# A change to a kernel

A Trainium2 kernel in Tile. Each change is traced through the code before it is run; then its result is given, and at the end why.

## The inputs

From the reference program:

~~~python
D_MODEL = 1024
BATCH = 1
SEQ = 512
DEPTH = 2
DEC_BATCH = 8
DEC_SEQ = 4
PAST_LEN = 4096
PAGE_SIZE = 128
HEAD_DIM = 64
N_HEADS = D_MODEL // HEAD_DIM
N_KV_HEADS = 4
Q_PER_KV = N_HEADS // N_KV_HEADS
WINDOW = 128
BLOCK = 128
C_CONV = D_MODEL
CONV_K = 31
D_FF = 2816
D_Q = N_HEADS * HEAD_DIM
D_KV = N_KV_HEADS * HEAD_DIM
D_IN = D_Q + 2 * D_KV + 2 * C_CONV + 2 * D_MODEL
SPLITS = (D_Q, D_Q + D_KV, D_Q + 2 * D_KV, D_Q + 2 * D_KV + 2 * C_CONV)
ALPHA = (2 * DEPTH) ** 0.25
BETA = (8 * DEPTH) ** -0.25
LN_EPS = 1e-5
ATTN_SCALE = HEAD_DIM ** -0.5
NEG_INF = -1e30
kernel_name = "hybrid_swa_sink_conformer_conv_deepnorm_step"
_drawn_inputs = setup_inputs
def setup_inputs(seed: int = 0) -> dict:
    key = jax.random.key(seed)
    ks = jax.random.split(key, 32)
    f32 = jnp.float32
    def w(k, shape, fan_in, scale=1.0):
        return jax.random.normal(k, shape, f32) * (fan_in ** -0.5) * scale
    def gain(k, shape):
        return 1.0 + 0.01 * jax.random.normal(k, shape, f32)
    def bias(k, shape):
        return 0.01 * jax.random.normal(k, shape, f32)
    L = DEPTH
    return {
        "x_prompt": jax.random.normal(ks[0], (BATCH, SEQ, D_MODEL), f32),
        "x_sample": jax.random.normal(ks[1], (DEC_BATCH, DEC_SEQ, D_MODEL), f32),
        "cache_k": jax.random.normal(ks[2], (L, DEC_BATCH, WINDOW, N_KV_HEADS, HEAD_DIM), f32),
        "cache_v": jax.random.normal(ks[3], (L, DEC_BATCH, WINDOW, N_KV_HEADS, HEAD_DIM), f32),
        "state_conv": 0.5 * jax.random.normal(ks[4], (L, DEC_BATCH, CONV_K - 1, C_CONV), f32),
        "ffn1_up": w(ks[5], (L, D_MODEL, 2 * D_FF), D_MODEL),
        "ffn1_down": w(ks[6], (L, D_FF, D_MODEL), D_FF, BETA),
        "ln1_g": gain(ks[7], (L, D_MODEL)),
        "ln1_b": bias(ks[8], (L, D_MODEL)),
        "w_in": w(ks[9], (L, D_MODEL, D_IN), D_MODEL),
        "b_in": bias(ks[10], (L, D_IN)),
        "attn_sinks": 0.5 * jax.random.normal(ks[11], (L, N_HEADS), f32),
        "conv_dw_w": w(ks[12], (L, CONV_K, C_CONV), CONV_K),
        "conv_dw_b": bias(ks[13], (L, C_CONV)),
        "conv_ln_g": gain(ks[14], (L, C_CONV)),
        "conv_ln_b": bias(ks[15], (L, C_CONV)),
        "w_attn_out": w(ks[16], (L, D_Q, D_MODEL), D_Q),
        "w_conv_out": w(ks[17], (L, C_CONV, D_MODEL), C_CONV),
        "w_out": w(ks[18], (L, D_MODEL, D_MODEL), D_MODEL, BETA),
        "ln2_g": gain(ks[19], (L, D_MODEL)),
        "ln2_b": bias(ks[20], (L, D_MODEL)),
        "ffn2_up": w(ks[21], (L, D_MODEL, 2 * D_FF), D_MODEL),
        "ffn2_down": w(ks[22], (L, D_FF, D_MODEL), D_FF, BETA),
        "ln3_g": gain(ks[23], (L, D_MODEL)),
        "ln3_b": bias(ks[24], (L, D_MODEL)),
    }
def setup_inputs(seed=0):
    import zlib
    import numpy as np
    out = dict(_drawn_inputs(seed))
    spreads = {}
    factors = {'ln1_g': 4.092,
     'ln1_b': 3.926,
     'b_in': 5.143,
     'attn_sinks': 33.612,
     'conv_dw_b': 8.0,
     'conv_ln_g': 64.0,
     'conv_ln_b': 64.0,
     'ln2_g': 4.087,
     'ln2_b': 11.07,
     'ln3_g': 11.314,
     'ln3_b': 11.963}
    for name, (base, spread) in spreads.items():
        noise = np.random.default_rng([zlib.crc32(name.encode()), seed]).standard_normal(out[name].shape)
        drawn = base * np.exp(spread * noise) if base else spread * noise
        out[name] = __import__('jax').numpy.asarray(drawn.astype(out[name].dtype))
    for name, factor in factors.items():
        out[name] = (out[name] * factor).astype(out[name].dtype)
    return out
~~~

## The kernel

This version passes the check below. Parts that the changes do not touch are left out, as marked.

~~~python
from collections import deque
from contextlib import ExitStack
import numpy as np
import concourse.bass as bass
import concourse.tile as tile
from concourse import mybir
from concourse._compat import with_exitstack
from concourse.masks import make_identity
F32 = mybir.dt.float32
F32R = mybir.dt.float32r
BF16 = mybir.dt.bfloat16
I32 = mybir.dt.int32
AF = mybir.ActivationFunctionType
ALU = mybir.AluOpType
DM = 1024
SEQ = 512
DEPTH = 2
DB = 8
DS = 4
NS = DB * DS
NT = SEQ + NS
HT = NT // 2
HD = 64
NH = 16
NKV = 4
WIN = 128
KC = 31
DFF = 2816
DQ = NH * HD
DKV = NKV * HD
ALPHA = (2 * DEPTH) ** 0.25
EPS = 1e-5
BIG = 2.0 ** 110
O_K = DQ
O_V = DQ + DKV
O_U = DQ + 2 * DKV
O_UG = O_U + DM
O_GA = O_U + 2 * DM
O_GC = O_GA + DM
V_LN1G, V_LN1B, V_BIN, V_CB, V_CG, V_CBETA, V_LN2G, V_LN2B, V_LN3G, V_LN3B = (
    0, 8, 16, 60, 68, 76, 84, 92, 100, 108)
NVEC = 116
NKS = DB * WIN + NS
GROUPS = (3, 3, 3, 2)
QB = 4
QT = HT // QB
RS_SEED, RS_A, RS_B = 0x5F1FFFF9, 2.38924456, 0.703952253
SL = 7
SLOPES = (2.0 ** (-8.0 * np.arange(1, NH + 1) / NH)).astype(np.float32)
def shape_constants():
    import ml_dtypes
    r = np.arange(128)[:, None]
    c = np.arange(256)[None, :]
    dist = 128 + r - c
    nd = np.where((dist >= 0) & (dist <= WIN), -dist, -BIG).astype(np.float32)
    sb = np.full((128, NKS), -BIG, np.float32)
    p = np.arange(128)
    b, j = (p % NS) // DS, p % DS
    for q in range(128):
        for cc in range(WIN):
            if cc >= j[q]:
                sb[q, b[q] * WIN + cc] = -(WIN + j[q] - cc)
        for i in range(DS):
            if i <= j[q]:
                sb[q, DB * WIN + b[q] * DS + i] = -(j[q] - i)
    qs = np.zeros((128, 8), np.float32)
    ns = np.zeros((128, 4), np.float32)
    for u in range(2):
        for t in range(4):
            for par in range(2):
                s = np.float64(SLOPES[8 * u + 4 * par + t])
                qs[par * 64:(par + 1) * 64, 4 * u + t] = HD ** -0.5 / s
    for n in range(4):
        for t in range(4):
            ns[t * NS:(t + 1) * NS, n] = -SLOPES[4 * n + t]
    bf = ml_dtypes.bfloat16
    return {"c_nd": nd.astype(bf), "c_sb": sb.astype(bf), "c_qs": qs, "c_ns": ns}
class Ker:
    def __init__(self, ctx, tc, a):
        self.tc, self.nc, self.a = tc, tc.nc, a
        pool = lambda n, b, **k: ctx.enter_context(tc.tile_pool(name=n, bufs=b, **k))
        self.cp = pool("cp", 1)
        self.wp = pool("wp", 2)
        self.fp = pool("fp", 6)
        self.sp = pool("sp", 4)
        self.pp = pool("pp", 36)
        self.mp = pool("mp", 4)
        self.ps2 = pool("ps2", 3, space=bass.MemoryType.PSUM)
        self.ps1 = pool("ps1", 2, space=bass.MemoryType.PSUM)
        self.n = 0
        self.bg = deque()
        self.te = self.tv = 0.0
        self.later = deque()
        self.last = {}
    def nm(self, s):
        self.n += 1
        return f"{s}{self.n}"
    def pair(self, dt=F32):
        return self.pp.tile([128, 2, NT], dt, tag="pair", name=self.nm("pr"))
    def f1(self, dt=F32, shape=None):
        return self.fp.tile(shape or [128, 2, HT], dt, tag="f1", name=self.nm("f"))
    def st(self, dt=F32):
        return self.sp.tile([128, HT], dt, tag="st", name=self.nm("st"))
    def att(self, shape, dt=F32):
        return self.pp.tile(shape, dt, tag="pair", name=self.nm("at"))
    def sm(self, dt=F32):
        return self.mp.tile([128, 4], dt, tag="sm", name=self.nm("sm"))
    def p2(self, shape=None):
        return self.ps2.tile(shape or [128, 2, 512], F32, tag="ps2", name=self.nm("pa"))
    def p1(self, shape=None):
        return self.ps1.tile(shape or [128, 512], F32, tag="ps1", name=self.nm("pb"))
    def pump(self, k=None):
        while self.bg and (self.tv + 1.2 <= self.te if k is None else k > 0):
            self.bg.popleft()()
            self.tv += 1.2
            k = None if k is None else k - 1
    def plan(self):
        a, out = self.a, []
        def std(key, w, c0, r0=0, kk=8):
            def load(dst, w=w):
                src = w[r0:r0 + kk * 128, c0:c0 + 256].rearrange("(k p) c -> p k c", p=128)
                return self.nc.sync.dma_start(dst, src)
            out.append((key, kk, load))
        def qpiece(key, w, u, t0):
            def load(dst):
                d = dst.rearrange("p k (t b e) -> p k t b e", t=2, b=2)
                for tt in range(2):
                    src = w[:, 512 * u + 64 * (t0 + tt):512 * u + 512].rearrange("(k p) c -> p k c", p=128)
                    for ab in range(2):
                        self.nc.sync.dma_start(d[:, :, tt, ab, :], src[:, :, 256 * ab:256 * ab + 64])
            out.append((key, 8, load))
        def opiece(key, w, c0):
            def load(dst):
                for ab in range(2):
                    src = w[:, c0:c0 + 256].rearrange("(u b t e) c -> e b u t c", u=2, b=2, t=4)
                    for u in range(2):
                        self.nc.sync.dma_start(dst[64 * ab:64 * ab + 64, 4 * u:4 * u + 4, :], src[:, ab, u])
            out.append((key, 8, load))
        def ffn(l, f):
            up, dn = a[f + "_up"][l], a[f + "_down"][l]
            for key in self.ffn_order():
                if key[0] == "dn":
                    g, p = key[1:]
                    std((l, f) + key, dn, p * 256, r0=g * 768, kk=2 * GROUPS[g])
                else:
                    std((l, f) + key, up, (DFF if key[0] == "u" else 0) + key[1] * 256)
# ... lines 147 to 166 left out
    def ffn_order(self):
        o = []
        for g, n in enumerate(GROUPS):
            for i in range(n):
                o += [("a", 3 * g + i), ("u", 3 * g + i)]
                if i == 0 and g > 0:
                    o += [("dn", g - 1, p) for p in range(4)]
        o += [("dn", len(GROUPS) - 1, p) for p in range(4)]
        return o
    def mix_order(self):
        o = [("k", 0), ("ug", 0), ("ua", 0), ("v", 0), ("q", 0), ("q", 1), ("ug", 1), ("ua", 1),
             ("q", 2), ("q", 3), ("ug", 2), ("ua", 2), ("ug", 3), ("ua", 3)]
        for p in range(4):
            o += [("ga", p), ("ao", p)]
        for kind in ("gc", "co", "wo"):
            o += [(kind, p) for p in range(4)]
        return o
    def prep(self, pin=False, first=False):
# ... lines 185 to 187 left out
        raw = self.wp.tile([128, 8, 256], F32, tag="raw", name=self.nm("raw"))
# ... lines 189 to 192 left out
        for k in range(0, kk, 4):
            n = min(4, kk - k)
            src = raw[:, k:k + n, :]
            wh = self.pp.tile([128, 4, 256], F32R, tag="pair", name=self.nm("wh"))
            wl = self.pp.tile([128, 4, 256], F32R, tag="pair", name=self.nm("wl"))
# ... lines 198 to 203 left out
    def after(self, ins, key):
        if key in self.last:
            self.tc.add_manual_dep(
                ins.ins, self.last[key].ins.name,
                mybir.DependencyInfo(mybir.DependencyClass.NoSync, mybir.DependencyReason.DATA), reason=key)
    def ahead(self, n):
        while self.loaded < min(self.pi + n, len(self.pieces)):
            self.prep(True)
    def W(self, *key, la=2):
        while self.loaded < min(self.pi + la, len(self.pieces)):
            self.prep()
        k, ms, kk = self.ready.popleft()
        assert k == key, (k, key)
        self.pi += 1
        return ms, kk
    def unit(self, w, xs, hf):
        ms, kk = w
        ps = self.p2()
# ... lines 222 to 237 left out
    def split(self, hi, lo, src):
        ins = self.nc.scalar.copy(hi, src)
        self.nc.vector.tensor_tensor(lo, src, hi.bitcast(F32), op=ALU.subtract)
        return ins
    def ln_sum(self, acc, Y, hf, p):
        hs = slice(hf * HT, (hf + 1) * HT)
        if p:
            a = acc[0][:, :, hs]
            self.nc.vector.tensor_tensor(a, Y[0][:, :, hs] if p == 1 else a, Y[p][:, :, hs], op=ALU.add)
    def ln_fin(self, acc, Y, hf, emit):
# ... lines 248 to 265 left out
        def scale():
# ... lines 267 to 272 left out
            new = lambda: self.sp.tile([128, QB], F32, tag="nw", name=self.nm("nw"))[:QT]
# ... lines 274 to 300 left out
    def ln_out(self, X, l, vg, vb, func=AF.Identity):
        vec = self.vec[l]
        def emit(p, y, hs):
            xf = self.f1()
            for m in range(2):
                c = 2 * p + m
                self.nc.scalar.activation(xf[:, m], y[:, m, hs], func,
                                          scale=vec[:, vg + c:vg + c + 1], bias=vec[:, vb + c:vb + c + 1])
            xh, xl = X[p]
            self.split(xh[:, :, hs], xl[:, :, hs], xf)
        return emit
    def hl(self):
        return self.pair(F32R), self.pair(F32R)
    def residual(self, X):
        Y = []
        for xh, xl in X:
            y = self.pair()
            self.nc.scalar.mul(y, xh.bitcast(F32), ALPHA)
            self.nc.vector.scalar_tensor_tensor(y, xl.bitcast(F32), ALPHA, y, op0=ALU.mult, op1=ALU.add)
            Y.append(y)
        return Y
    def ffn(self, l, f, X, vg, vb, last):
        nc = self.nc
        H = {}
        Y = []
        def silu(w, hf):
            ps = self.unit(w, X, hf)
            sa = self.f1()
            self.last["up"] = nc.scalar.activation(sa, ps, AF.Silu)
            return sa
        def gated(w, h, hf, sa):
            hs = slice(hf * HT, (hf + 1) * HT)
            ps = self.unit(w, X, hf)
            nc.vector.tensor_tensor(sa, ps, sa, op=ALU.mult)
            self.split(h[0][:, :, hs], h[1][:, :, hs], sa)
        def new_h(g):
            h = self.hl()
            H.setdefault(g, []).append(h)
            return h
        def up(g, i):
            j = 3 * g + i
            w = self.W(l, f, "a", j, la=3 if j < 9 else 2)
            sa = [silu(w, hf) for hf in range(2)]
            w = self.W(l, f, "u", j, la=3 if j < 9 else 2)
            h = new_h(g)
            for hf in range(2):
                gated(w, h, hf, sa[hf])
        def up_first():
            ws = [self.W(l, f, k, j, la=4 - 2 * j - (k == "u")) for j in range(2) for k in ("a", "u")]
            hs = [new_h(0) for j in range(2)]
            for hf in range(2):
                for j in range(2):
                    gated(ws[2 * j + 1], hs[j], hf, silu(ws[2 * j], hf))
        def down_unit(w, g, p, hf):
            hs = slice(hf * HT, (hf + 1) * HT)
            ps = self.unit(w, H[g], hf)
            nc.vector.scalar_tensor_tensor(Y[p][:, :, hs], ps, 0.5, Y[p][:, :, hs], op0=ALU.mult, op1=ALU.add)
        def down(g):
            for p in range(4):
                w = self.W(l, f, "dn", g, p)
                for hf in range(2):
                    down_unit(w, g, p, hf)
            del H[g]
# ... lines 364 to 380 left out
        def pre(hf):
            sa = silu(wa, hf)
            if hf == 0:
                self.ahead(4)
                ws.extend(self.W(l, f, "dn", 3, p, la=1) for p in range(4))
            gated(wu, h, hf, sa)
            if hf == 1:
                self.ahead(2)
        return self.tail(lambda p, hf: down_unit(ws[p], 3, p, hf), 0, Y, None if last else X, l, vg, vb, pre)
    def flush(self):
        while self.later:
            self.later.popleft()()
    def tail(self, un, first, Y, XN, l, vg, vb, pre=None):
        emit = self.final_out(l, vg, vb) if XN is None else self.ln_out(XN, l, vg, vb)
        acc = self.pair(), self.pair()
# ... lines 396 to 417 left out
    def final_out(self, l, vg, vb):
        vec = self.vec[l]
        def emit(p, y, hs):
            for m in range(2):
                c = 2 * p + m
                self.nc.scalar.activation(y[:, m, hs], y[:, m, hs], AF.Identity,
                                          scale=vec[:, vg + c:vg + c + 1], bias=vec[:, vb + c:vb + c + 1])
        return emit
# ... lines 426 to 438 left out
    def setup(self):
        nc, a, cp = self.nc, self.a, self.cp
        t = lambda s, d, n: cp.tile(s, d, tag=n, name=n)
        self.ident = t([128, 128], F32, "ident")
        make_identity(nc, self.ident)
        self.ones = t([128, 128], F32, "ones")
        nc.vector.memset(self.ones, 1.0 / DM)
        X = [self.hl() for _ in range(4)]
        xin = []
        for b in range(5):
            n = 128 if b < 4 else NS
            xi = self.att([128, 8, 128])
            src = a["x_prompt"][0, b * 128:(b + 1) * 128, :] if b < 4 else \
                a["x_sample"].rearrange("b j d -> (b j) d")
            dma = nc.sync.dma_start(xi[:n].rearrange("p c d -> p (c d)"), src)
            if b:
                self.tc.keep_in_program_order(dma)
            xin.append(xi)
            if b == 2:
                self.prep(first=True)
        for b in range(5):
            n = 128 if b < 4 else NS
            ps = self.p2([128, 8, 128])
            for c in range(8):
                nc.tensor.transpose(ps[:, c, :n], xin[b][:n, c, :], self.ident[:n, :n])
            for p in range(4):
                xh, xl = X[p]
                sl = slice(b * 128, b * 128 + n)
                self.split(xh[:, :, sl], xl[:, :, sl], ps[:, 2 * p:2 * p + 2, :n])
        return X
    def setup2(self):
        nc, a, cp = self.nc, self.a, self.cp
        t = lambda s, d, n: cp.tile(s, d, tag=n, name=n)
        self.nd = t([128, 256], BF16, "nd")
        self.sb = t([128, NKS], BF16, "sb")
        self.qs = t([128, 8], F32, "qs")
        self.ns = t([128, 4], F32, "ns")
        for dst, s in ((self.nd, "c_nd"), (self.sb, "c_sb"), (self.qs, "c_qs"), (self.ns, "c_ns")):
            nc.gpsimd.dma_start(dst, a[s])
        self.vec, self.cw, self.nsk, self.nsks, self.bv = [], [], [], [], []
    def setup_layer(self, l):
        nc, a, cp = self.nc, self.a, self.cp
        t = lambda s, d, n: cp.tile(s, d, tag=n, name=self.nm(n))
        rows = self.f1(shape=[128, 128])
        for o, nme in ((V_LN1G, "ln1_g"), (V_LN1B, "ln1_b"), (V_CB, "conv_dw_b"), (V_CG, "conv_ln_g"),
                       (V_CBETA, "conv_ln_b"), (V_LN2G, "ln2_g"), (V_LN2B, "ln2_b"),
                       (V_LN3G, "ln3_g"), (V_LN3B, "ln3_b")):
            nc.gpsimd.dma_start(rows[o:o + 8, :], a[nme][l].rearrange("(c p) -> c p", p=128))
        bq = a["b_in"][l, 0:DQ].rearrange("(u b t e) -> b u t e", u=2, b=2, t=4)
        for ab in range(2):
            for u in range(2):
                o = V_BIN + 4 * u
                nc.gpsimd.dma_start(rows[o:o + 4, 64 * ab:64 * ab + 64], bq[ab, u])
        nc.gpsimd.dma_start(rows[V_BIN + 8:V_BIN + 44, :],
                            a["b_in"][l, DQ:].rearrange("(c p) -> c p", p=128))
        ps = self.p1()
        nc.tensor.transpose(ps[:, :NVEC], rows[:NVEC, :], self.ident[:NVEC, :NVEC])
        vec = t([128, NVEC], F32, f"vec{l}")
        nc.vector.tensor_copy(vec, ps[:, :NVEC])
        cw = t([128, KC * 8], F32, "cw")
        wr = a["conv_dw_w"][l].rearrange("k (c p) -> (k c) p", p=128)
        ps = self.p1()
        for h in range(2):
            rows = self.f1(shape=[128, 128])
            nc.gpsimd.dma_start(rows[:124, :], wr[124 * h:124 * h + 124, :])
            nc.tensor.transpose(ps[:, 124 * h:124 * h + 124], rows[:124, :], self.ident[:124, :124])
        self.after(nc.vector.tensor_copy(cw, ps[:, :248]), "cw")
        nsk = t([128, NH], F32, f"nsk{l}")
        nc.gpsimd.dma_start(nsk, a["attn_sinks"][l:l + 1, :].to_broadcast([128, NH]))
        nc.vector.tensor_scalar_mul(nsk, nsk, -1.0)
        nsks = t([128, 4], F32, f"nsks{l}")
        sk4 = a["attn_sinks"][l].rearrange("(n t) -> t n", t=4)
        for tt in range(4):
            nc.gpsimd.dma_start(nsks[tt * NS:(tt + 1) * NS, :], sk4[tt:tt + 1, :].to_broadcast([NS, 4]))
        nc.vector.tensor_scalar_mul(nsks, nsks, -1.0)
        bv = t([128, DKV], F32, "bv")
        self.after(nc.gpsimd.dma_start(bv, a["b_in"][l:l + 1, O_V:O_V + DKV].to_broadcast([128, DKV])), "bv")
        self.vec.append(vec)
        self.cw.append(cw)
        self.nsk.append(nsk)
        self.nsks.append(nsks)
        self.bv.append(bv)
    def shift_caches(self, l):
        nc, a = self.nc, self.a
        go = lambda dst, src: self.after(nc.gpsimd.dma_start(dst, src), "up")
        nk, nv, ncv = a["new_k_sample"], a["new_v_sample"], a["new_conv_sample"]
        go(nk[l, :, 0:WIN - DS].rearrange("b w h d -> b (w h d)"),
                            a["cache_k"][l, :, DS:WIN].rearrange("b w h d -> b (w h d)"))
        go(nv[l, :, 0:WIN - DS].rearrange("b w h d -> b (w h d)"),
                            a["cache_v"][l, :, DS:WIN].rearrange("b w h d -> b (w h d)"))
        go(ncv[l, :, 0:KC - 1 - DS].rearrange("b w c -> b (w c)"),
                            a["state_conv"][l, :, DS:KC - 1].rearrange("b w c -> b (w c)"))
    def mix(self, l, X):
        nc, a = self.nc, self.a
        vec, cw = self.vec[l], self.cw[l]
        bin_ = lambda c: vec[:, V_BIN + c:V_BIN + c + 1]
        sl = lambda hf: slice(hf * HT, (hf + 1) * HT)
        PB = SEQ - HT
        kf = self.cp.tile([128, 2, HT], F32, tag="kf", name=self.nm("kf"))
        kh, kl = self.hl()
        wk = self.W(l, "k", 0)
        def k_unit(hf):
            ps = self.unit(wk, X, hf)
            kk = kf if hf else self.f1()
            for m in range(2):
                nc.scalar.activation(kk[:, m], ps[:, m], AF.Identity, bias=bin_(8 + m))
            self.split(kh[:, :, sl(hf)], kl[:, :, sl(hf)], kk)
        U, C = {}, {}
        uo = self.cp.tile([128, 8, KC - 1 + NS], F32, tag="uo", name=self.nm("uo"))
        def glu(p):
            u = self.pp.tile([128, 2, KC - 1 + SEQ], F32, tag="pair", name=self.nm("u"))
            se = self.f1(shape=[128, 2, DB, KC - 1 + DS])
            sg = {}
            st = {}
            sn = self.f1(shape=[128, 2, 256])
            def state_load():
                nc.gpsimd.memset(u[:, :, 0:KC - 1], 0.0)
                rows = a["state_conv"][l, :, :, p * 256:(p + 1) * 256].rearrange("(g b) w c -> g (b w) c", g=2)
                for g in range(2):
                    nc.sync.dma_start(sn[:120, g, :], rows[g])
            def state():
                ps = self.p1()
                for m in range(2):
                    for g in range(2):
                        o = (2 * m + g) * 120
                        nc.tensor.transpose(ps[:, o:o + 120], sn[:120, g, m * 128:(m + 1) * 128],
                                            self.ident[:120, :120])
                nc.scalar.copy(se[:, :, :, 0:KC - 1],
                               ps[:, :480].rearrange("p (m b w) -> p m b w", m=2, b=DB))
            def g_unit(hf):
                if hf == 0:
                    state_load()
                    st["wg"] = self.W(l, "ug", p)
                ps = self.unit(st["wg"], X, hf)
                sg[hf] = self.f1()
                for m in range(2):
                    c = 20 + 2 * p + m
                    nc.scalar.activation(sg[hf][:, m], ps[:, m], AF.Sigmoid, bias=bin_(c))
# ... lines 577 to 603 left out
                def tap(k):
                    def go():
                        for m in range(2):
                            c = 2 * p + m
                            self.last["cw"] = nc.vector.scalar_tensor_tensor(
                                cc[:, m, 0:SEQ], u[:, m, k:k + SEQ], cw[:, 8 * k + c:8 * k + c + 1],
                                cc[:, m, 0:SEQ], op0=ALU.mult, op1=ALU.add)
                    return go
# ... lines 612 to 627 left out
        vx = self.cp.tile([128, 5, NKV, HD], F32, tag="vx", name=self.nm("vx"))
        def values():
            ms, _ = self.W(l, "v", 0)
            for b in range(5):
                n = 128 if b < 4 else NS
                ps = self.p1()
                ts = slice(b * 128, b * 128 + n)
                for k in range(8):
                    xh, xl = X[k // 2]
                    h, lo = xh[:, k % 2, ts], xl[:, k % 2, ts]
                    wh, wl = ms[k // 4][0][:, k % 4, :], ms[k // 4][1][:, k % 4, :]
                    nc.tensor.matmul(ps[:n, :DKV], lhsT=h, rhs=wh, start=k == 0, stop=False)
                    nc.tensor.matmul(ps[:n, :DKV], lhsT=lo, rhs=wh, start=False, stop=False)
                    nc.tensor.matmul(ps[:n, :DKV], lhsT=h, rhs=wl, start=False, stop=k == 7)
                self.te += 2.6
                self.tv += 1.0
                v = vx[:n, b].rearrange("p n e -> p (n e)")
                self.last["bv"] = nc.vector.tensor_tensor(v, ps[:n, :DKV], self.bv[l][:n], op=ALU.add)
                if b == 3:
                    nc.gpsimd.dma_start(a["new_v_prompt"][l, 0].rearrange("w h d -> w (h d)"), v)
                if b == 4:
                    nv = a["new_v_sample"][l, :, WIN - DS:].rearrange("b j h d -> b j (h d)")
                    for s in range(DB):
                        nc.gpsimd.dma_start(nv[s], v[s * DS:(s + 1) * DS, :])
        def key_out():
            ps = self.p1()
            ko = self.f1(shape=[128, 2, DKV])
            for u in range(2):
                nc.tensor.transpose(ps[:, u * 128:(u + 1) * 128], kf[:, u, PB - 128:PB], self.ident)
            for u in range(2):
                nc.tensor.transpose(ps[:NS, 256 + u * 128:256 + (u + 1) * 128], kf[:, u, PB:], self.ident)
            nc.scalar.copy(ko[:, 0], ps[:, 0:256])
            nc.scalar.copy(ko[:NS, 1], ps[:NS, 256:512])
            nc.gpsimd.dma_start(a["new_k_prompt"][l, 0].rearrange("w h d -> w (h d)"), ko[:, 0])
            nk = a["new_k_sample"][l, :, WIN - DS:].rearrange("b j h d -> b j (h d)")
            for s in range(DB):
                nc.gpsimd.dma_start(nk[s], ko[s * DS:(s + 1) * DS, 1])
        qb = self.cp.tile([128, 8], F32, tag="qb", name=self.nm("qb"))
        nc.vector.tensor_tensor(qb, vec[:, V_BIN:V_BIN + 8], self.qs, op=ALU.mult)
        Q = {}
        qsn = self.cp.tile([128, 2, 4, NS], F32, tag="qsn", name=self.nm("qsn"))
        def q_unit(i, hf):
            if hf == 0:
                Q[i] = self.hl() + (self.W(l, "q", i),)
            qh, ql, w = Q[i]
            ps = self.unit(w, X, hf)
            qf = self.f1()
            for m in range(2):
                c = 2 * i + m
                nc.scalar.activation(qf[:, m], ps[:, m], AF.Identity, scale=self.qs[:, c:c + 1], bias=qb[:, c:c + 1])
            self.split(qh[:, :, sl(hf)], ql[:, :, sl(hf)], qf)
            if hf == 1:
                nc.gpsimd.tensor_copy(qsn[:, i // 2, 2 * (i % 2):2 * (i % 2) + 2, :], qf[:, :, PB:])
        AT = {}
        def attn(u, par, b):
            box = {}
            return [lambda: a_score(u, par, b, box), lambda: a_turn(u, par, b, box), lambda: a_value(u, par, b, box)]
        def a_score(u, par, b, box):
            n = 2 * u + par
            pr = slice(64 * par, 64 * par + 64)
            if (u, 0) not in AT:
                AT[u, 0], AT[u, 1] = self.pair(), self.pair()
            s = self.p2([128, 4, 256])
            k0 = max(0, b - 1) * 128
            for t in range(4):
                qh, ql, _ = Q[2 * u + t // 2]
                qs_ = slice(b * 128, b * 128 + 128)
                lh, ll = qh[pr, t % 2, qs_], ql[pr, t % 2, qs_]
                rh, rl = kh[pr, u, k0:k0 + 256], kl[pr, u, k0:k0 + 256]
                nc.tensor.matmul(s[:, t, :], lhsT=lh, rhs=rh, start=t % 2 == 0, stop=False, skip_group_check=True)
                nc.tensor.matmul(s[:, t, :], lhsT=ll, rhs=rh, start=False, stop=False, skip_group_check=True)
                nc.tensor.matmul(s[:, t, :], lhsT=lh, rhs=rl, start=False, stop=True, skip_group_check=True)
            nk = 256 if b else 128
            P = self.att([128, 4, 257])
            negm, den = self.sm(), self.sm()
            nc.gpsimd.tensor_copy(P[:, :, nk:nk + 1], self.nsk[l][:, 4 * n:4 * n + 4].unsqueeze(2))
            for t in range(4):
                h = 4 * n + t
                nc.vector.tensor_tensor_reduce(
                    out=P[:, t, :nk], in0=s[:, t, :nk], in1=self.nd[:, 256 - nk:], scale=-float(SLOPES[h]),
                    scalar=self.nsk[l][:, h:h + 1], op0=ALU.add, op1=ALU.min, accum_out=negm[:, t:t + 1])
            for t in range(4):
                nc.scalar.activation(P[:, t, :nk + 1], P[:, t, :nk + 1], AF.Exp, scale=-1.0,
                                     bias=negm[:, t:t + 1], accum_out=den[:, t:t + 1])
            nc.vector.reciprocal(den, den)
            for t in range(4):
                nc.scalar.mul(P[:, t, :nk], P[:, t, :nk], den[:, t:t + 1])
            box["P"] = P
            self.te += 1.3
            self.tv += 1.5
        def a_turn(u, par, b, box):
            P, nb = box["P"], 2 if b else 1
            box["PT"] = []
            for kb in range(nb):
                pt = self.p1()
                for t in range(4):
                    nc.tensor.transpose(pt[:, t * 128:(t + 1) * 128], P[:, t, kb * 128:(kb + 1) * 128], self.ident)
                PT = self.att([128, 512])
                nc.scalar.copy(PT, pt)
                box["PT"].append(PT)
            self.te += 0.45 * nb
        def a_value(u, par, b, box):
            n, nb = 2 * u + par, 2 if b else 1
            pr = slice(64 * par, 64 * par + 64)
            po = self.p1()
            for kb in range(nb):
                PT = box["PT"][kb]
                vb = b - nb + 1 + kb
                nc.tensor.matmul(po[:HD], lhsT=vx[:, vb, n], rhs=PT, start=kb == 0, stop=kb == nb - 1)
            for i in range(2):
                nc.scalar.copy(AT[u, i][pr, :, b * 128:(b + 1) * 128],
                               po[:HD, 256 * i:256 * i + 256].rearrange("p (t q) -> p t q", t=2))
            self.te += 0.85 * nb
        KT, VC = {}, {}
        def s_load(u):
            kn = self.att([128, DB, 128])
            nc.sync.dma_start(kn, a["cache_k"][l].rearrange("b w h d -> w b (h d)")[:, :, u * 128:(u + 1) * 128])
            kt = self.att([128, NKS])
            ps = self.p2([128, 8, 128])
            for b in range(DB):
                nc.tensor.transpose(ps[:, b, :], kn[:, b, :], self.ident)
            nc.vector.tensor_copy(kt[:, 0:512], ps[:, 0:4].rearrange("p b k -> p (b k)"))
            nc.scalar.copy(kt[:, 512:1024], ps[:, 4:8].rearrange("p b k -> p (b k)"))
            nc.gpsimd.tensor_copy(kt[:, 1024:], kf[:, u, PB:])
            KT[u] = kt
        def s_attn(u, par):
            box = {}
            return [lambda: s_score(u, par, box), lambda: s_turn(u, par, box), lambda: s_value(u, par, box)]
        def s_score(u, par, box):
            n = 2 * u + par
            pr = slice(64 * par, 64 * par + 64)
            kt = KT[u]
            vc = self.f1(shape=[128, DB, HD])
            nc.sync.dma_start(vc, a["cache_v"][l].rearrange("b w h d -> w b h d")[:, :, n, :])
            q = qsn[pr, u].rearrange("p t s -> p (t s)")
            sa, sb_ = self.p2(), self.p1()
            third = NKS // 3
            outs = [sa[:, 0, :third], sa[:, 1, :third], sb_[:, :third]]
            S = self.att([128, NKS + 1])
            mins = self.sm()
            nc.gpsimd.tensor_copy(S[:, NKS:], self.nsks[l][:, n:n + 1])
            for i in range(3):
                nc.tensor.matmul(outs[i], lhsT=q, rhs=kt[pr, i * third:(i + 1) * third], start=True, stop=True)
                nc.vector.tensor_tensor_reduce(
                    out=S[:, i * third:(i + 1) * third], in0=outs[i], in1=self.sb[:, i * third:(i + 1) * third],
                    scale=self.ns[:, n:n + 1], scalar=self.nsks[l][:, n:n + 1] if i == 0 else mins[:, i - 1:i],
                    op0=ALU.add, op1=ALU.min, accum_out=mins[:, i:i + 1])
            den = self.sm()
            nc.scalar.activation(S, S, AF.Exp, scale=-1.0, bias=mins[:, 2:3], accum_out=den[:, 0:1])
            nc.vector.reciprocal(den[:, 1:2], den[:, 0:1])
            nc.scalar.mul(S[:, :NKS], S[:, :NKS], den[:, 1:2])
            box["S"], box["vc"] = S, vc
            self.te += 1.9
            self.tv += 1.5
        def s_turn(u, par, box):
            S = box["S"]
            pa, pb = self.p2([128, 8, 128]), self.p1()
            PT = self.att([128, 8, 128])
            pn = self.st()
            for b in range(DB):
                nc.tensor.transpose(pa[:, b, :], S[:, b * 128:(b + 1) * 128], self.ident)
            nc.tensor.transpose(pb[:NS, :128], S[:, 1024:NKS], self.ident)
            nc.scalar.copy(PT[:, 0:4], pa[:, 0:4])
            nc.vector.tensor_copy(PT[:, 4:8], pa[:, 4:8])
            nc.scalar.copy(pn[:NS, :128], pb[:NS, :128])
            box["PT"], box["pn"] = PT, pn
            self.te += 1.0
            self.tv += 0.6
        def s_value(u, par, box):
            n = 2 * u + par
            pr = slice(64 * par, 64 * par + 64)
            PT, pn, vc = box["PT"], box["pn"], box["vc"]
            po = self.p1()
            for b in range(DB):
                nc.tensor.matmul(po[:HD, :128], lhsT=vc[:, b], rhs=PT[:, b, :],
                                 start=b == 0, stop=False)
            nc.tensor.matmul(po[:HD, :128], lhsT=vx[:NS, 4, n], rhs=pn[:NS, :128],
                             start=False, stop=True)
            for i in range(2):
                nc.scalar.copy(AT[u, i][pr, :, SEQ:],
                               po[:HD, 64 * i:64 * i + 64].rearrange("p (t q) -> p t q", t=2))
        self.te = self.tv = 0.0
        g0, g1, g2, g3 = (glu(p) for p in range(4))
        k_unit(0)
        g0[0]()
        g0[2]()
        k_unit(1)
# ... lines 815 to 817 left out
        key_out()
        self.pump()
        qs = [lambda i=i, hf=hf: q_unit(i, hf) for i in range(4) for hf in range(2)]
        for q in qs[:4]:
            q()
            self.pump()
        G = {}
        def gate(kind, p, hf, c0):
            if hf == 0:
                G[kind, p] = self.W(l, kind, p), {}
            w, sg = G[kind, p]
            ps = self.unit(w, X, hf)
            self.tv -= 0.7
            for m in range(2):
                if kind == "gc":
                    if (hf, m) == (0, 0):
                        GC[p] = self.pair()
                    o = GC[p][:, m, sl(hf)]
                else:
                    if m == 0:
                        sg[hf] = self.f1()
                    o = sg[hf][:, m]
                nc.scalar.activation(o, ps[:, m], AF.Sigmoid, bias=bin_(c0 + 2 * p + m))
        GC = {}
        ga = [lambda p=p, hf=hf: gate("ga", p, hf, 28) for p in range(4) for hf in range(2)]
        units = []
        for u in range(2):
            units += [attn(u, par, b) for par in range(2) for b in range(4)]
            units += [s_attn(u, par) for par in range(2)]
        fill = deque(g1 + qs[4:] + g2 + g3 + ga[:2])
        units[0][0]()
        for i, un in enumerate(units):
            if i + 1 < len(units):
                if (i + 1) % 10 == SL:
                    s_load((i + 1) // 10)
                units[i + 1][0]()
                self.pump()
            un[1]()
            self.pump()
            if fill and (i < 19):
                fill.popleft()()
            self.pump()
            un[2]()
            self.pump()
        assert not fill
        po = self.p2([128, 8, 128])
        for c in range(8):
            nc.tensor.transpose(po[:KC - 1 + NS, c, :], uo[:, c, :], self.ident)
        us = self.att([128, 8, 128])
        nc.scalar.copy(us[:KC - 1 + NS], po[:KC - 1 + NS])
        usf = us.rearrange("p c d -> p (c d)")
        nc.gpsimd.dma_start(a["new_conv_prompt"][l, 0], usf[0:KC - 1, :])
        for s in range(DB):
            nc.gpsimd.dma_start(a["new_conv_sample"][l, s, KC - 1 - DS:, :],
                                usf[KC - 1 + s * DS:KC - 1 + (s + 1) * DS, :])
        AH = []
        for u in range(2):
            for i in range(2):
                h, lo = self.hl()
                self.split(h, lo, AT[u, i])
                AH.append((h, lo))
        M = []
        for p in range(4):
# ... lines 881 to 883 left out
            sg = G["ga", p][1]
            self.pump()
            wo = self.W(l, "ao", p)
            M.append(self.pair())
            for hf in range(2):
                ps = self.unit(wo, AH, hf)
                nc.vector.tensor_tensor(M[p][:, :, sl(hf)], ps, sg[hf], op=ALU.mult)
                self.pump()
        self.pump(1000)
        cl = [C[p] for p in range(4)]
        def c_out(p, y, hs):
            for m in range(2):
                c = 2 * p + m
                nc.scalar.activation(y[:, m, hs], y[:, m, hs], AF.Silu, scale=vec[:, V_CG + c:V_CG + c + 1],
                                     bias=vec[:, V_CBETA + c:V_CBETA + c + 1])
        acc = self.pair(), self.pair()
# ... lines 900 to 907 left out
        Y = []
        CH = []
# ... lines 910 to 915 left out
        MH = []
# ... lines 917 to 925 left out
        W = {}
        def un(p, hf):
            if p not in W:
                W[p] = self.W(l, "wo", p)
            ps = self.unit(W[p], MH, hf)
            nc.vector.tensor_tensor(Y[p][:, :, sl(hf)], ps, Y[p][:, :, sl(hf)], op=ALU.add)
        XN = [self.hl() for _ in range(4)]
        return self.tail(un, 1, Y, XN, l, V_LN2G, V_LN2B)
@with_exitstack
def hybrid_step(ctx: ExitStack, tc: tile.TileContext, aps):
    k = Ker(ctx, tc, aps)
    k.plan()
    X = k.setup()
    for l in range(DEPTH):
        X = k.ffn(l, "ffn1", X, V_LN1G, V_LN1B, False)
        X = k.mix(l, X)
        X = k.ffn(l, "ffn2", X, V_LN3G, V_LN3B, l == DEPTH - 1)
_INS = ["x_prompt", "x_sample", "cache_k", "cache_v", "state_conv", "ffn1_up", "ffn1_down", "ln1_g", "ln1_b",
        "w_in", "b_in", "attn_sinks", "conv_dw_w", "conv_dw_b", "conv_ln_g", "conv_ln_b", "w_attn_out",
        "w_conv_out", "w_out", "ln2_g", "ln2_b", "ffn2_up", "ffn2_down", "ln3_g", "ln3_b"]
_OUTS = [("y_prompt", (1, SEQ, DM)), ("y_sample", (DB, DS, DM)),
# ... lines 947 to 949 left out
def kernel(**inputs):
# ... lines 951 to 955 left out
    for name, v in named:
        arrays[f"in_{name}_dram"] = v
        aps[name] = nc.dram_tensor(f"in_{name}_dram", v.shape, mybir.dt.from_np(v.dtype), kind="ExternalInput").ap()
    for name, shape in _OUTS:
        aps[name] = nc.dram_tensor(f"out_{name}_dram", shape, F32, kind="ExternalOutput").ap()
# ... lines 961 to 965 left out
~~~

## The check

Each version is built for the chip and then run in the instruction-level simulator with its race detector on. The run must end, and the outputs must be finite and agree with the reference within bounds. A version can fail by a data race, a semaphore race, a deadlock, NaN or inf, wrong values, a read of memory that it has not written, or a refusal by the build. The simulator fills memory that was never written with NaN and refuses most reads of bytes that still belong to an earlier tile. Tile gives a tile its slot at its first write; tiles of one tag take their slots in the order in which the code first writes them, while other ready work may be reordered; a deadlock over slots is found when the kernel is built.

## Change 1, to the kernel above

~~~diff
--- before.py
+++ after.py
@@ -40,12 +40,13 @@
 V_LN1G, V_LN1B, V_BIN, V_CB, V_CG, V_CBETA, V_LN2G, V_LN2B, V_LN3G, V_LN3B = (
     0, 8, 16, 60, 68, 76, 84, 92, 100, 108)
 NVEC = 116
-NKS = DB * WIN + NS
+NKS = WIN + NS
 GROUPS = (3, 3, 3, 2)
 QB = 4
 QT = HT // QB
 RS_SEED, RS_A, RS_B = 0x5F1FFFF9, 2.38924456, 0.703952253
-SL = 7
+SAT = (6, 7, 9, 11, 12, 14)
+FAT = (8, 14)
 SLOPES = (2.0 ** (-8.0 * np.arange(1, NH + 1) / NH)).astype(np.float32)
 def shape_constants():
     import ml_dtypes
@@ -55,26 +56,24 @@
     nd = np.where((dist >= 0) & (dist <= WIN), -dist, -BIG).astype(np.float32)
     sb = np.full((128, NKS), -BIG, np.float32)
     p = np.arange(128)
-    b, j = (p % NS) // DS, p % DS
+    b, t, j = p // (4 * DS), p // DS % 4, p % DS
     for q in range(128):
-        for cc in range(WIN):
-            if cc >= j[q]:
-                sb[q, b[q] * WIN + cc] = -(WIN + j[q] - cc)
-        for i in range(DS):
-            if i <= j[q]:
-                sb[q, DB * WIN + b[q] * DS + i] = -(j[q] - i)
+        for cc in range(j[q], WIN):
+            sb[q, cc] = -(WIN + j[q] - cc)
+        for i in range(j[q] + 1):
+            sb[q, WIN + b[q] * DS + i] = -(j[q] - i)
     qs = np.zeros((128, 8), np.float32)
     ns = np.zeros((128, 4), np.float32)
     for u in range(2):
-        for t in range(4):
+        for h in range(4):
             for par in range(2):
-                s = np.float64(SLOPES[8 * u + 4 * par + t])
-                qs[par * 64:(par + 1) * 64, 4 * u + t] = HD ** -0.5 / s
+                s = np.float64(SLOPES[8 * u + 4 * par + h])
+                qs[par * 64:(par + 1) * 64, 4 * u + h] = HD ** -0.5 / s
     for n in range(4):
-        for t in range(4):
-            ns[t * NS:(t + 1) * NS, n] = -SLOPES[4 * n + t]
+        ns[:, n] = -SLOPES[4 * n + t]
+    sel = -(np.arange(4)[:, None] == t[None, :]).astype(np.float32)
     bf = ml_dtypes.bfloat16
-    return {"c_nd": nd.astype(bf), "c_sb": sb.astype(bf), "c_qs": qs, "c_ns": ns}
+    return {"c_nd": nd.astype(bf), "c_sb": sb.astype(bf), "c_qs": qs, "c_ns": ns, "c_sel": sel}
 class Ker:
     def __init__(self, ctx, tc, a):
         self.tc, self.nc, self.a = tc, tc.nc, a
@@ -473,7 +472,11 @@
         self.sb = t([128, NKS], BF16, "sb")
         self.qs = t([128, 8], F32, "qs")
         self.ns = t([128, 4], F32, "ns")
-        for dst, s in ((self.nd, "c_nd"), (self.sb, "c_sb"), (self.qs, "c_qs"), (self.ns, "c_ns")):
+        self.sel = t([4, 128], F32, "sel")
+        self.qsn = t([128, 2, 2, DB, 4 * DS], F32, "qsn")
+        nc.gpsimd.memset(self.qsn, 0.0)
+        for dst, s in ((self.nd, "c_nd"), (self.sb, "c_sb"), (self.qs, "c_qs"), (self.ns, "c_ns"),
+                       (self.sel, "c_sel")):
             nc.gpsimd.dma_start(dst, a[s])
         self.vec, self.cw, self.nsk, self.nsks, self.bv = [], [], [], [], []
     def setup_layer(self, l):
@@ -507,10 +510,11 @@
         nc.gpsimd.dma_start(nsk, a["attn_sinks"][l:l + 1, :].to_broadcast([128, NH]))
         nc.vector.tensor_scalar_mul(nsk, nsk, -1.0)
         nsks = t([128, 4], F32, f"nsks{l}")
-        sk4 = a["attn_sinks"][l].rearrange("(n t) -> t n", t=4)
-        for tt in range(4):
-            nc.gpsimd.dma_start(nsks[tt * NS:(tt + 1) * NS, :], sk4[tt:tt + 1, :].to_broadcast([NS, 4]))
-        nc.vector.tensor_scalar_mul(nsks, nsks, -1.0)
+        sk4 = self.sp.tile([128, QB], F32, tag="nw", name=self.nm("nw"))
+        nc.gpsimd.dma_start(sk4[:4], a["attn_sinks"][l].rearrange("(n t) -> t n", t=4))
+        ps = self.p1()
+        nc.tensor.matmul(ps[:, :4], lhsT=self.sel, rhs=sk4[:4], start=True, stop=True)
+        nc.vector.tensor_copy(nsks, ps[:, :4])
         bv = t([128, DKV], F32, "bv")
         self.after(nc.gpsimd.dma_start(bv, a["b_in"][l:l + 1, O_V:O_V + DKV].to_broadcast([128, DKV])), "bv")
         self.vec.append(vec)
@@ -665,7 +669,7 @@
         qb = self.cp.tile([128, 8], F32, tag="qb", name=self.nm("qb"))
         nc.vector.tensor_tensor(qb, vec[:, V_BIN:V_BIN + 8], self.qs, op=ALU.mult)
         Q = {}
-        qsn = self.cp.tile([128, 2, 4, NS], F32, tag="qsn", name=self.nm("qsn"))
+        qsn = self.qsn
         def q_unit(i, hf):
             if hf == 0:
                 Q[i] = self.hl() + (self.W(l, "q", i),)
@@ -677,7 +681,12 @@
                 nc.scalar.activation(qf[:, m], ps[:, m], AF.Identity, scale=self.qs[:, c:c + 1], bias=qb[:, c:c + 1])
             self.split(qh[:, :, sl(hf)], ql[:, :, sl(hf)], qf)
             if hf == 1:
-                nc.gpsimd.tensor_copy(qsn[:, i // 2, 2 * (i % 2):2 * (i % 2) + 2, :], qf[:, :, PB:])
+                for par in range(2):
+                    pr = slice(64 * par, 64 * par + 64)
+                    t0 = 2 * (i % 2) * DS
+                    nc.gpsimd.tensor_copy(
+                        qsn[pr, i // 2, par, :, t0:t0 + 2 * DS].rearrange("p b (t j) -> p t b j", t=2),
+                        qf[pr, :, PB:].rearrange("p t (b j) -> p t b j", b=DB))
         AT = {}
         def attn(u, par, b):
             box = {}
@@ -738,74 +747,82 @@
                 nc.scalar.copy(AT[u, i][pr, :, b * 128:(b + 1) * 128],
                                po[:HD, 256 * i:256 * i + 256].rearrange("p (t q) -> p t q", t=2))
             self.te += 0.85 * nb
-        KT, VC = {}, {}
+        KT, VC, SA = {}, {}, {}
         def s_load(u):
             kn = self.att([128, DB, 128])
-            nc.sync.dma_start(kn, a["cache_k"][l].rearrange("b w h d -> w b (h d)")[:, :, u * 128:(u + 1) * 128])
-            kt = self.att([128, NKS])
+            us_ = slice(u * 128, (u + 1) * 128)
+            nc.sync.dma_start(kn, a["cache_k"][l].rearrange("b w h d -> w b (h d)")[:, :, us_])
+            kt = KT[u] = self.att([128, DB, 128])
             ps = self.p2([128, 8, 128])
             for b in range(DB):
                 nc.tensor.transpose(ps[:, b, :], kn[:, b, :], self.ident)
-            nc.vector.tensor_copy(kt[:, 0:512], ps[:, 0:4].rearrange("p b k -> p (b k)"))
-            nc.scalar.copy(kt[:, 512:1024], ps[:, 4:8].rearrange("p b k -> p (b k)"))
-            nc.gpsimd.tensor_copy(kt[:, 1024:], kf[:, u, PB:])
-            KT[u] = kt
-        def s_attn(u, par):
-            box = {}
-            return [lambda: s_score(u, par, box), lambda: s_turn(u, par, box), lambda: s_value(u, par, box)]
-        def s_score(u, par, box):
-            n = 2 * u + par
-            pr = slice(64 * par, 64 * par + 64)
-            kt = KT[u]
-            vc = self.f1(shape=[128, DB, HD])
-            nc.sync.dma_start(vc, a["cache_v"][l].rearrange("b w h d -> w b h d")[:, :, n, :])
-            q = qsn[pr, u].rearrange("p t s -> p (t s)")
-            sa, sb_ = self.p2(), self.p1()
-            third = NKS // 3
-            outs = [sa[:, 0, :third], sa[:, 1, :third], sb_[:, :third]]
-            S = self.att([128, NKS + 1])
-            mins = self.sm()
-            nc.gpsimd.tensor_copy(S[:, NKS:], self.nsks[l][:, n:n + 1])
-            for i in range(3):
-                nc.tensor.matmul(outs[i], lhsT=q, rhs=kt[pr, i * third:(i + 1) * third], start=True, stop=True)
+            nc.vector.tensor_copy(kt[:, 0:4], ps[:, 0:4])
+            nc.scalar.copy(kt[:, 4:8], ps[:, 4:8])
+            VC[u] = self.att([128, DB, 128])
+            nc.sync.dma_start(VC[u], a["cache_v"][l].rearrange("b w h d -> w b (h d)")[:, :, us_])
+            self.te += 0.9
+        def s_old():
+            ps = self.p1([128, 2, 2, DB, 4 * DS])
+            for u in range(2):
+                for b in range(DB):
+                    nc.tensor.matmul(ps[:, u, :, b, :], lhsT=KT[u][:, b, :], rhs=qsn[:, u, :, b, :],
+                                     start=True, stop=True)
+            st = SA["st"] = self.f1(shape=[128, 4, 128])
+            nc.scalar.copy(st.rearrange("p n q -> p (n q)"), ps.rearrange("p u r b x -> p (u r b x)"))
+            self.te += 1.0
+        def s_score():
+            ps = self.p2()
+            s = lambda n, o, w: ps[:, n % 2, (n // 2) * NKS + o:(n // 2) * NKS + o + w]
+            for n in range(4):
+                nc.tensor.transpose(s(n, 0, WIN), SA["st"][:, n, :], self.ident)
+            for n in range(4):
+                u, pr = n // 2, slice(64 * (n % 2), 64 * (n % 2) + 64)
+                nc.tensor.matmul(s(n, WIN, NS), lhsT=qsn[pr, u, n % 2].rearrange("p b x -> p (b x)"),
+                                 rhs=kf[pr, u, PB:], start=True, stop=True)
+            P = SA["P"] = self.att([128, 4, NKS + 1])
+            mins, den = self.sm(), self.sm()
+            nc.gpsimd.tensor_copy(P[:, :, NKS:], self.nsks[l].unsqueeze(2))
+            for n in range(4):
                 nc.vector.tensor_tensor_reduce(
-                    out=S[:, i * third:(i + 1) * third], in0=outs[i], in1=self.sb[:, i * third:(i + 1) * third],
-                    scale=self.ns[:, n:n + 1], scalar=self.nsks[l][:, n:n + 1] if i == 0 else mins[:, i - 1:i],
-                    op0=ALU.add, op1=ALU.min, accum_out=mins[:, i:i + 1])
-            den = self.sm()
-            nc.scalar.activation(S, S, AF.Exp, scale=-1.0, bias=mins[:, 2:3], accum_out=den[:, 0:1])
-            nc.vector.reciprocal(den[:, 1:2], den[:, 0:1])
-            nc.scalar.mul(S[:, :NKS], S[:, :NKS], den[:, 1:2])
-            box["S"], box["vc"] = S, vc
-            self.te += 1.9
-            self.tv += 1.5
-        def s_turn(u, par, box):
-            S = box["S"]
-            pa, pb = self.p2([128, 8, 128]), self.p1()
-            PT = self.att([128, 8, 128])
-            pn = self.st()
-            for b in range(DB):
-                nc.tensor.transpose(pa[:, b, :], S[:, b * 128:(b + 1) * 128], self.ident)
-            nc.tensor.transpose(pb[:NS, :128], S[:, 1024:NKS], self.ident)
-            nc.scalar.copy(PT[:, 0:4], pa[:, 0:4])
-            nc.vector.tensor_copy(PT[:, 4:8], pa[:, 4:8])
-            nc.scalar.copy(pn[:NS, :128], pb[:NS, :128])
-            box["PT"], box["pn"] = PT, pn
-            self.te += 1.0
+                    out=P[:, n, :NKS], in0=s(n, 0, NKS), in1=self.sb, scale=self.ns[:, n:n + 1],
+                    scalar=self.nsks[l][:, n:n + 1], op0=ALU.add, op1=ALU.min, accum_out=mins[:, n:n + 1])
+            for n in range(4):
+                nc.scalar.activation(P[:, n], P[:, n], AF.Exp, scale=-1.0, bias=mins[:, n:n + 1],
+                                     accum_out=den[:, n:n + 1])
+            nc.vector.reciprocal(den, den)
+            for n in range(4):
+                nc.scalar.mul(P[:, n, :NKS], P[:, n, :NKS], den[:, n:n + 1])
+            self.te += 0.7
+            self.tv += 1.2
+        def s_turn():
+            P, ps = SA["P"], self.p2()
+            for n in range(4):
+                q = slice(n * 128, n * 128 + 128)
+                nc.tensor.transpose(ps[:, 0, q], P[:, n, :WIN], self.ident)
+                nc.tensor.transpose(ps[:NS, 1, q], P[:, n, WIN:NKS], self.ident)
+            PT, pn = self.f1(shape=[128, 2, 2, DB, 4 * DS]), self.f1(shape=[128, 512])
+            nc.scalar.copy(PT.rearrange("p u r b x -> p (u r b x)"), ps[:, 0])
+            nc.vector.tensor_copy(pn[:NS], ps[:NS, 1])
+            SA["PT"], SA["pn"] = PT, pn
+            self.te += 0.9
             self.tv += 0.6
-        def s_value(u, par, box):
-            n = 2 * u + par
-            pr = slice(64 * par, 64 * par + 64)
-            PT, pn, vc = box["PT"], box["pn"], box["vc"]
-            po = self.p1()
-            for b in range(DB):
-                nc.tensor.matmul(po[:HD, :128], lhsT=vc[:, b], rhs=PT[:, b, :],
-                                 start=b == 0, stop=False)
-            nc.tensor.matmul(po[:HD, :128], lhsT=vx[:NS, 4, n], rhs=pn[:NS, :128],
-                             start=False, stop=True)
-            for i in range(2):
-                nc.scalar.copy(AT[u, i][pr, :, SEQ:],
-                               po[:HD, 64 * i:64 * i + 64].rearrange("p (t q) -> p t q", t=2))
+        def s_value():
+            PT, pn = SA["PT"], SA["pn"]
+            ps = self.p2()
+            for u in range(2):
+                nc.tensor.matmul(ps[:, u, :256], lhsT=vx[:NS, 4, 2 * u:2 * u + 2].rearrange("p n e -> p (n e)"),
+                                 rhs=pn[:NS, 256 * u:256 * u + 256], start=True, stop=False)
+                o = ps[:, u, :256].rearrange("p (r b x) -> p r b x", r=2, b=DB)
+                for b in range(DB):
+                    nc.tensor.matmul(o[:, :, b, :], lhsT=VC[u][:, b, :], rhs=PT[:, u, :, b, :],
+                                     start=False, stop=b == DB - 1)
+            for n in range(4):
+                u, pr = n // 2, slice(64 * (n % 2), 64 * (n % 2) + 64)
+                o = ps[pr, u, (n % 2) * 128:(n % 2) * 128 + 128].rearrange("p (b t j) -> p t b j", b=DB, t=4)
+                for i in range(2):
+                    nc.scalar.copy(AT[u, i][pr, :, SEQ:].rearrange("p t (b j) -> p t b j", b=DB),
+                                   o[:, 2 * i:2 * i + 2])
+            self.te += 2.0
         self.te = self.tv = 0.0
         g0, g1, g2, g3 = (glu(p) for p in range(4))
         k_unit(0)
@@ -840,23 +857,25 @@
                 nc.scalar.activation(o, ps[:, m], AF.Sigmoid, bias=bin_(c0 + 2 * p + m))
         GC = {}
         ga = [lambda p=p, hf=hf: gate("ga", p, hf, 28) for p in range(4) for hf in range(2)]
-        units = []
-        for u in range(2):
-            units += [attn(u, par, b) for par in range(2) for b in range(4)]
-            units += [s_attn(u, par) for par in range(2)]
+        units = [attn(u, par, b) for u in range(2) for par in range(2) for b in range(4)]
         fill = deque(g1 + qs[4:] + g2 + g3 + ga[:2])
+        at = dict(zip(SAT, (lambda: s_load(0), lambda: s_load(1), s_old, s_score, s_turn, s_value)))
         units[0][0]()
         for i, un in enumerate(units):
             if i + 1 < len(units):
-                if (i + 1) % 10 == SL:
-                    s_load((i + 1) // 10)
                 units[i + 1][0]()
                 self.pump()
             un[1]()
             self.pump()
-            if fill and (i < 19):
+            if fill:
                 fill.popleft()()
             self.pump()
+            if i in at:
+                at[i]()
+                self.pump()
+            if fill and i in FAT:
+                fill.popleft()()
+                self.pump()
             un[2]()
             self.pump()
         assert not fill
~~~

### Trace

1. The hunks, in order.
- Constants: `NKS` 1056 to 160; `SL` replaced by `SAT`, `FAT`.
- `shape_constants`: row order of `sb`, `ns` becomes (b t j); new `c_sel` [4,128].
- `setup2`: cp tiles `sel`, `qsn` [128,2,2,8,16], GpSimd memset, one more DMA.
- `setup_layer`: `nsks` from `sk4` (tag "nw"), a matmul into ps1, a DVE copy.
- `mix`: `qsn` shared by both layers; `q_unit` writes it by two GpSimd copies.
- Sample attention: `s_load`, `s_old`, `s_score`, `s_turn`, `s_value`; tags pair, f1, sm, ps1, ps2.
- Schedule: 16 units, `at`, extra fills.

2. Constants. Row p = 16b + 4t + j. Row 127: b=7, t=3, j=3; cached keys 3..127 get -(131-cc), new keys at columns 156..159, inside 160. The loop variable is renamed `h`, so the array `t` survives for `ns[:, n] = -SLOPES[4 * n + t]` and `sel`. `kernel` is partly left out, so how `c_sel` enters `aps` is not printed.

3. `nsks`. `lhsT=self.sel` [4,128], `rhs=sk4[:4]` [4,4] with QB = 4, both fp32 at partition 0. Output [p,n] = -sink[4n + t(p)], which matches the row order and carries the removed negation. Only `sk4[:4]` is written and only that is read. Its single reader needs `sel` and a ps1 slot, so the "nw" slot frees early.

4. `qsn`. For i=0, t0=0; i=1, t0=8; i=2 and 3 repeat this at u=1. Both sides are [64,2,8,4], starting at partition 0 or 64. Written: `qsn[pr, u, par]`, all 16 columns. The blocks with r different from the partition half are written only by the memset and stay zero in both layers. The copies overwrite memset bytes on the same partitions. Size is 2 KiB against 1 KiB before; `sb` shrinks from 2112 to 320 bytes, so cp does not grow.

5. Fill count. `g0[0]`, `g0[2]` and `g_unit(hf)` are printed, the list itself is left out. The old loop popped once for i = 0..18, at most 19 items. The new loop pops 16 + 2 = 18. With L items per glu list the count is 3L + 6: L=4 gives 18, L=5 gives 21, which the passing code could not have drained. So the count is at most 18 and `assert not fill` holds.

6. Are the u=1 queries traced before use? With L=4, pops 0..3 are g1 and pops 4..7 are q_unit(2,0), (2,1), (3,0), (3,1). `units[8][0]` is traced at the top of i=7, ahead of pop 7, and reads `Q[2 * u + t // 2]` for Q[2], Q[3], tokens 0..127. Those lie in half 0 (HT = 272), written at pops 4 and 6. `units[9]` (128..255) is half 0 as well; `units[10]` (256..383) is traced at i=9, after pop 7. A smaller L moves these pops earlier. `s_old` at i=9 finds all of `qsn` written.

7. `s_old`. `ps` is 2·2·8·16 = 512 fp32, one bank. Per matmul: lhsT [128 (h d),128 keys], rhs [128,2,16], output [128,2,16] at columns 256u + 128r + 16b. The zero half of `qsn` removes the other head. Each has `start=True, stop=True`; the Trainium skill, "PSUM — Partial Sum Buffer", states that such a start clears bits, not data, so earlier results stay. u=0..1, b=0..7 cover all 512 columns before the copy. `st[:, n]` is [key, (b t j)] with n = 2u + r.

8. `s_score`. `s(n,...)` is bank n%2, columns 160·(n//2) onward, ending at 320. Transposes fill 0..127 and 160..287, matmuls 128..159 and 288..319, so `s(n, 0, NKS)` is fully written. Do two row tiles share a bank? n=0,2 use partitions 0..63 and bank 0; n=1,3 use 64..127 and bank 1, so the two halves never meet. The remaining pair is a K=128 transpose and a K=64 matmul in one bank. The same PSUM page measured the collision for different row tiles of one tiling mode; these two use overlapping PE rows, and "TensorE: Matmul & The Clock Gate" states that weight loads overlap only when the row group differs and that matmuls end in program order. `qsn[pr, u, n % 2]` is the written block, 128 contiguous columns. `P` is 644 fp32, under the pair size; column 160 holds the negated sink.

9. `s_turn`. Bank 0 takes four [128,128] transposes; bank 1 takes [32,128] outputs on partitions 0..31. ScalarE reads bank 0, DVE reads `ps[:NS, 1]`, different banks, all written. `PT` is (n b x) = (u r b x).

10. `s_value`. For each u the first matmul starts bank u and writes [128,256] from `vx[:NS, 4]`, setting bits on all four quadrants. The eight matmuls add at columns 128r + 16b..+16, where the bits are set. Only b=7 has `stop=True`; no later start touches that bank, and bank 1 holds its own group. Whether the builder checks a group whose members have differing output patterns is not printed. Reads take partitions of par, columns 128·par, the diagonal blocks. `AT[u,i]` holds t = 2i, 2i+1 with tokens (b j), as `o[:, 2 * i:2 * i + 2]` gives. `AT[1, *]` exists from i=7.

11. f1 slots, six. A deadlock needs an allocation while six held tiles all have later readers. `st` is held i=9 to 11, `PT` and `pn` i=12 to 14. Pops: g2 at i=8, 8, 9, 10; g3 at 11..14; ga[0] at the extra pop of 14, after `s_value`; ga[1] at 15. During i=12..14 the printed glu tiles are `se`, `sn`, `sg[0]`, `sg[1]`; `sn` is read by `state()`. With `PT`, `pn` that is at most six from g3. All four `glu(p)` allocate `se` and `sn` up front, but slots come at first write. Whether `se` of g2 is still held depends on the left-out conv lines. The old code held one f1 tile, `vc`, here; the new one holds two.

12. Pair slots, 36. New holders: `KT` two tiles until i=9, `VC` two until i=14, `kn` briefly, `P` i=11..12. The old code held `kt`, `S`, `PT` and `kn`. The peak rises by about two near i=7..9; the total cannot be formed because `prep` and conv are partly left out. Each PSUM tile is read within its own function, and `mins`, `den` likewise.

13. Weighing. No fault follows from the printed lines: layouts agree, each read has a writer, and fills drain. The riskiest new access is the accumulation `o[:, :, b, :]` with `start=False`, opened by the preceding `start=True` matmul over `ps[:, u, :256]`. Next come f1 and pair slot pressure, which could give a build-time deadlock, and a check on the group. The forecast is a pass.

Verdict before the run: it passes the check (chance of passing: 68 in 100).

### Result

The version passed the check.

## Why change 1 passed

A near version failed with a data race:

~~~text
PsumBankConflict: PSUM bank conflict (core 0): PE WRITE(pa646_6695) and the earlier PE WRITE(pa646_6695) both use PSUM bank 2, partitions 0-31, and nothing orders them: the earlier instruction is PE instruction #4774 and engine PE is only synchronized with PE instructions through #4701. PSUM collision: two Tensor Engine matmuls from different row tiles (stationary operands at SBUF partitions 0 and 64, tiling mode 64x128) write the same PSUM bank quadrant (partitions 0-127 and 0-127) without ordering. The PE array runs different row tiles of one tiling mode concurrently; on trn2 this is NRT error 1004 (PSUM_COLLISION) at 4 or more fp32 columns per matmul and silently wrong sums at 1-2 columns [cut]
~~~

From that version to this one:

~~~diff
--- before.py
+++ after.py
@@ -773,5 +773,5 @@
         def s_score():
             ps = self.p2()
-            s = lambda n, o, w: ps[:, n // 2, (n % 2) * NKS + o:(n % 2) * NKS + o + w]
+            s = lambda n, o, w: ps[:, n % 2, (n // 2) * NKS + o:(n // 2) * NKS + o + w]
             for n in range(4):
                 nc.tensor.transpose(s(n, 0, WIN), SA["st"][:, n, :], self.ident)
~~~

The fragile place is the loop in `s_score` that scores the new keys. Its four matmuls use `lhsT=qsn[pr, u, n % 2]` with `pr` at partitions 0..63 for even n and 64..127 for odd n, so K = 64 and the output covers 128 partitions and NS = 32 columns. Even and odd n are therefore different row tiles of one tiling mode.

The rule is in the message and in the Trainium skill, "PSUM — Partial Sum Buffer", which agree: different row tiles of one tiling mode may not write one bank and quadrant unordered, even at disjoint columns.

The protecting line is `ps[:, n % 2, (n // 2) * NKS + o:...]`. The bank index equals the partition half: n = 0, 2 write columns 128..159 and 288..319 of the tile's first bank, n = 1, 3 the same columns of its second.

The near version had `ps[:, n // 2, ...]`, which puts n = 0, 1 in one bank and n = 2, 3 in the other. Its message names stationary operands at partitions 0 and 64, mode 64x128, in `pa646_6695`; only this line differs from the passing version, and among the writes it moves only these matmuls have K = 64, so it is one of these pairs. `a_score` also slices by `pr`, but each call has one `par` and its own `self.p2` tile. A run on the chip: not run.

The trace in hindsight. Step 8 decided it: it asked whether two row tiles share a bank and closed the question with bank n%2 matching the partition half. One statement in step 11 is false, without effect on the forecast: the old code did not hold one f1 tile `vc` during the sample units. `units[9][0]()` was traced before `units[8][2]()`, so two `vc` tiles were held at once, and the two tiles `PT` and `pn` are no rise over that. Step 13 ranked the `start=False` accumulation in `s_value` as the riskiest access, while the near version broke at the bank index of step 8. The pass settles, for the build and simulator only, the doubts over `c_sel` reaching `aps` (step 2), a group check (step 10), and f1 and pair slots (steps 11, 12). Steps 5, 6 and 11 rested on an inferred length of the glu list; steps 2, 11 and 12 on left-out lines of `kernel`, conv and `prep`.

To carry over. When a change packs several matmuls with K below 128 into one PSUM tile, list for each its operand start partition and its bank. Matmuls of one tiling mode that start at different partitions must not write the same bank and quadrant unordered, whatever their columns.
